# A change to a kernel

A Trainium2 kernel in raw Bass. Each change is traced through the code before it is run; then its result is given, and at the end why.

## The inputs

From the reference program:

~~~python
D_MODEL = 1024
BATCH = 1
SEQ = 256
DEPTH = 1
MOBA_HEADS = 8
MOBA_HEAD_DIM = 64
MOBA_WIDTH = MOBA_HEADS * MOBA_HEAD_DIM
MOBA_BLOCK = 256
MOBA_TOPK = 3
MOBA_QCHUNK = 16
HGRN_HEADS = 4
HGRN_EXPAND = 128
HGRN_HEAD_DIM = 128
HGRN_WIDTH = HGRN_HEADS * HGRN_EXPAND
HGRN_CHUNK = 64
IN_SIZES = (MOBA_WIDTH, MOBA_WIDTH, MOBA_WIDTH,
            HGRN_WIDTH, HGRN_WIDTH, HGRN_WIDTH, HGRN_WIDTH,
            D_MODEL, D_MODEL)
IN_COLS = sum(IN_SIZES)
PEER_HEADS = 8
PEER_NKEYS = 128
PEER_EXPERTS = PEER_NKEYS * PEER_NKEYS
PEER_KEY_DIM = 128
PEER_HALF = PEER_KEY_DIM // 2
PEER_TOPK = 16
PEER_TOKEN_CHUNK = 512
DEEPNORM_ALPHA = (2.0 * DEPTH) ** 0.25
DEEPNORM_BETA = (8.0 * DEPTH) ** -0.25
LN_EPS = 1e-5
RMS_EPS = 1e-6
kernel_name = "hybrid_moba_hgrn2_peer_deepnorm_adaln"
F32 = jnp.float32
_drawn_inputs = setup_inputs
def setup_inputs(seed: int = 0) -> dict:
    key = jax.random.key(seed)
    ks = jax.random.split(key, 20)
    D, L = D_MODEL, DEPTH
    n = jax.random.normal
    return {
        'x': n(ks[0], (BATCH, SEQ, D), F32),
        'c': n(ks[1], (BATCH, D), F32),
        'w_ada': n(ks[2], (L, D, 6 * D), F32) * (0.5 * D ** -0.5),
        'b_ada': n(ks[3], (L, 6 * D), F32) * 0.01,
        'w_in': n(ks[4], (L, D, IN_COLS), F32) * D ** -0.5,
        'w_branch_a': n(ks[5], (L, MOBA_WIDTH, D), F32) * (MOBA_WIDTH ** -0.5 * DEEPNORM_BETA),
        'w_branch_b': n(ks[6], (L, HGRN_WIDTH, D), F32) * (HGRN_WIDTH ** -0.5 * DEEPNORM_BETA),
        'w_out': n(ks[7], (L, D, D), F32) * (D ** -0.5 * DEEPNORM_BETA),
        'hgrn_lb': 1.0 + 0.1 * n(ks[8], (L + 1, HGRN_WIDTH), F32),
        'hgrn_norm_g': 1.0 + 0.01 * n(ks[9], (L, HGRN_WIDTH), F32),
        'ln1_g': 1.0 + 0.01 * n(ks[10], (L, D), F32),
        'ln1_b': 0.01 * n(ks[11], (L, D), F32),
        'peer_wq': n(ks[12], (L, D, PEER_HEADS * PEER_KEY_DIM), F32) * D ** -0.5,
        'peer_subkeys': n(ks[13], (L, PEER_HEADS, 2, PEER_NKEYS, PEER_HALF), F32) * PEER_HALF ** -0.5,
        'peer_u': n(ks[14], (L, PEER_EXPERTS, D), F32) * D ** -0.5,
        'peer_v': n(ks[15], (L, PEER_EXPERTS, D), F32) * DEEPNORM_BETA,
        'ln2_g': 1.0 + 0.01 * n(ks[16], (L, D), F32),
        'ln2_b': 0.01 * n(ks[17], (L, D), F32),
    }
def setup_inputs(seed=0):
    import zlib
    import numpy as np
    out = dict(_drawn_inputs(seed))
    spreads = {}
    factors = {'b_ada': 5.304,
     'hgrn_lb': 23.841,
     'hgrn_norm_g': 200.0,
     'ln1_g': 66.909,
     'ln1_b': 66.349,
     'ln2_g': 194.414,
     'ln2_b': 188.271,
     'w_branch_a': 2.78}
    for name, (base, spread) in spreads.items():
        noise = np.random.default_rng([zlib.crc32(name.encode()), seed]).standard_normal(out[name].shape)
        drawn = base * np.exp(spread * noise) if base else spread * noise
        out[name] = __import__('jax').numpy.asarray(drawn.astype(out[name].dtype))
    for name, factor in factors.items():
        out[name] = (out[name] * factor).astype(out[name].dtype)
    return out
~~~

## The kernel

This version passes the check below. Parts that the changes do not touch are left out, as marked.

~~~python
from contextlib import ExitStack
import concourse.bass as bass
from concourse import mybir
P = 128
F32 = mybir.dt.float32
F32R = mybir.dt.float32r
U32 = mybir.dt.uint32
I32 = mybir.dt.int32
ALU = mybir.AluOpType
ACT = mybir.ActivationFunctionType
AX = mybir.AxisListType.X
T = 256
TT = T // P
D = 1024
KC = D // P
HEADS = 8
DH = 64
HG = 4
CH = 64
NCH = T // CH
NK = 128
PH = 8
TOPK = 16
# ... lines 24 to 32 left out
NG = NK // 2
RING = 4
FIRST = 6
FW = 256 * FIRST
# ... lines 37 to 49 stand in the diff
    return sum(1 for p in OH_AT if p // 2 <= g)
# ... lines 51 to 57 stand in the diff
def used(b, h=1):
    return 2 * (b - FIRST) + h + 1
# ... lines 60 to 62 left out
def ada_at(b):
# ... lines 64 to 68 left out
            out = list(range(first, min(first + n, ADA_TILES)))
        first += n
# ... lines 71 to 77 stand in the diff
            return nc.alloc_sbuf_tensor_at(name, [P] + list(shape), dt, offset=base + 4 * at)
        def sem(name):
            return ctx.enter_context(nc.semaphore(name))
# ... lines 81 to 83 left out
        a_hi = sb("a_hi", 12288, [KC, T], F32R)
        a_lo = sb("a_lo", 14336, [KC, T], F32R)
        SM, AR = 16384, 17344
        small_at = [SM]
        def small(name, n, dt=F32):
            at = small_at[0]
            small_at[0] += -(-n // 8) * 8
            assert small_at[0] <= AR
            return sb(name, at, [n], dt)
        ident = small("ident", P)
# ... lines 94 to 99 left out
        token = small("token", 1)
# ... lines 101 to 121 left out
        std = small("std", TT)
        rstd = small("rstd", TT)
        shift1 = small("shift1", 1)
# ... lines 125 to 130 stand in the diff
        ada1 = [sb(f"ada1_{s}", AR + (0, 8192, 19456)[s], [2, D]) for s in range(CHUNK_SLOTS)]
        lf = sb("lf", AR + 0, [HG * T])
# ... lines 133 to 171 left out
        qpT = sb("qpT", AR + 20480, [PH, T])
        keys = sb("keys", AR + 27648, [PH, 2 * NK])
        R0 = AR + 32768
# ... lines 175 to 200 stand in the diff
        ln2_b = sb("ln2_b", E0 + 4096, [D])
        z2 = sb("z2", E0 + 5120, [TT, D])
        ln1_g = sb("ln1_g", E0 + 7168, [D])
# ... lines 204 to 208 left out
        pw = [bank("pw0"), bank("pw1")]
        pv = [bank("pv0"), bank("pv1")]
        px = [bank("px0"), bank("px1"), bank("px2"), bank("px3")]
        p1 = [pw[1], pv[0], pv[1], px[1], px[2], px[3]]
        def x1_columns(t, k):
            bank = pv[0] if t == 1 and k in (2, 3) else px[2 * t + k // 4]
            return bank[:, (k % 4) * P:(k % 4 + 1) * P]
        def acc_bank(b):
# ... lines 217 to 224 stand in the diff
        piece_used = sem("piece_used")
# ... lines 226 to 270 left out
        score_done, score_used = sem("score_done"), sem("score_used")
        best_ready, gate_exp, gate_ready = sem("best_ready"), sem("gate_exp"), sem("gate_ready")
# ... lines 273 to 279 stand in the diff
        wsplit_hi, wsplit_lo = sem("wsplit_hi"), sem("wsplit_lo")
# ... lines 281 to 285 left out
        block = ctx.enter_context(nc.Block())
# ... lines 287 to 294 stand in the diff
                if m - RING == ADDED:
                    sp.wait_ge(hi_ready, ADDED + 1)
                elif m >= RING:
                    sp.wait_ge(lo_ready, lo_count(m - RING))
                sp.dma_start(raw[:, m % RING], piece_src(m)).then_inc(raw_landed[m % RING], 16)
# ... lines 300 to 302 left out
            def load_ada1(c):
                s = c % CHUNK_SLOTS
                if c >= CHUNK_SLOTS:
                    sp.wait_ge(mod1_ready, c - CHUNK_SLOTS + 1)
# ... lines 307 to 318 left out
            def load_ada(t):
# ... lines 320 to 322 left out
                src = w_ada_d[t * P:(t + 1) * P, 0:ADA_W] if t < KC else ada3_d[c][:, s]
# ... lines 324 to 338 left out
            for b in range(FIRST + 2, NA):
# ... lines 340 to 342 left out
                if b == BRANCH + 2:
                    sp.wait_ge(pv_done, HEADS)
                    sp.dma_start(x_nat[:, :, :], x_d.rearrange("(a p) n -> p a n", p=P)).then_inc(x_landed, 16)
                    sp.dma_start(ln_cols[:, :], ln1_cols_d).then_inc(x_landed, 16)
                    sp.wait_ge(o_done, TT)
                    sp.dma_start(gt1[:, :], b_ada_d[0:1, 2 * D:3 * D].rearrange("a n -> (a n)").partition_broadcast(P)) \
                        .then_inc(gt1_bias_landed, 16)
                if b == WQ:
                    sp.wait_ge(keys_cleared, 1)
# ... lines 352 to 372 stand in the diff
                        sp.wait_ge(piece_used, VP + GT2_ROW)
                    if k >= 2:
                        sp.wait_ge(gt2_summed, k - 1)
                    sp.dma_start(ada2[k % 2][:, :], w_ada_d[k * P:(k + 1) * P, 3 * D:4 * D]).then_inc(ada2_landed[k % 2], 16)
            for half in range(2):
                q = slice(half * 512, (half + 1) * 512)
                sp.wait_ge(z2_scaled, 2 * half + 2)
                sp.dma_start(out_d[0:P, q], z2[:, 0, q]).then_inc(out_done, 16)
            sp.wait_ge(z2_ready, 1)
            sp.dma_start(out_d[P:2 * P, 512:1024], z2[:, 1, 512:1024]).then_inc(out_done, 16)
            sp.wait_ge(z2_scaled, 5)
# ... lines 384 to 386 left out
        def _(pool):
# ... lines 388 to 392 left out
            def split_lo(m):
                pool.wait_ge(hi_ready, m + 1)
                nc.gpsimd.tensor_tensor(w_lo[:, m % RING], raw[:, m % RING], w_hi[:, m % RING].bitcast(F32), ALU.subtract) \
                    .then_inc(lo_ready, 1)
# ... lines 397 to 417 left out
            table = gates_d.rearrange("(n i f) o -> n i (f o)", i=P, n=ZERO_DMAS)
# ... lines 419 to 436 left out
            pool.dma_start(w_lo[:, ADDED % RING], piece_src(ADDED), accum_op=ALU.add).then_inc(lo_added, 16)
            for t in range(TT):
                pool.wait_ge(xn_ready[t], 2 + t)
            pool.dma_start(x1_d.rearrange("(a p) n -> p a n", p=P), x1[:, :, :]).then_inc(x1_spilled, 16)
            clear(14, ZERO_DMAS)
            pool.wait_ge(lo_ready, lo_count(UP - 1))
# ... lines 443 to 455 stand in the diff
            pool.dma_start(ln1_g[:, :], ln1_g_d.partition_broadcast(P)).then_inc(x1_back, 16)
            pool.dma_start(ln1_b[:, :], ln1_b_d.partition_broadcast(P)).then_inc(x1_back, 16)
            pool.dma_start(gt2_b[:, :], b_ada_d[0:1, 5 * D:6 * D].rearrange("a n -> (a n)").partition_broadcast(P)) \
# ... lines 459 to 464 stand in the diff
                pool.wait_ge(zn_ready, half + 1)
                nc.gpsimd.tensor_tensor(z2[:, 0, q], z2[:, 0, q], ln2_g[:, q], ALU.mult).then_inc(z2_scaled, 1)
                pool.wait_ge(z2_scaled, 2 * half + 1)
                nc.gpsimd.tensor_tensor(z2[:, 0, q], z2[:, 0, q], ln2_b[:, q], ALU.add).then_inc(z2_scaled, 1)
            pool.wait_ge(zn_ready, 3)
            nc.gpsimd.tensor_tensor(z2[:, 1, 0:512], z2[:, 1, 0:512], ln2_b[:, 0:512], ALU.add).then_inc(z2_scaled, 1)
        @block.scalar
        def _(act):
            def copy(out, in_, **kw):
                return nc.scalar.activation(out, in_, ACT.Copy, **kw)
# ... lines 475 to 666 left out
            def split_w(v):
                act.wait_ge(w_gated, v + 1)
                if v >= RING:
                    act.wait_ge(piece_used, VP + v - RING + 1)
# ... lines 671 to 709 stand in the diff
                nc.scalar.activation(std[:, t:t + 1], std[:, t:t + 1], ACT.Sqrt).then_inc(std2_ready, 1)
# ... lines 711 to 715 left out
                else:
                    act.wait_ge(rstd_ready, 1)
                    copy(z2[:, 1, 0:512], px[2][:, :], scale=rstd[:, 1:2]).then_inc(zn_ready, 1)
        @block.tensor
        def _(pe):
            def three(out, pairs, start=True, stop=True):
                for x, (lh, ll, rh, rl) in enumerate(pairs):
                    nc.tensor.matmul(out, lh, rh, start=start and x == 0, stop=False)
                    nc.tensor.matmul(out, lh, rl, start=False, stop=False)
                    last = nc.tensor.matmul(out, ll, rh, start=False, stop=stop and x == len(pairs) - 1)
                return last
            def weights(m):
                return w_hi[:, m % RING], w_lo[:, m % RING]
            def columns_piece(m, out, act_chunk=0, chunks=KC, cols=P, halves=None, x_hi=a_hi, x_lo=a_lo):
                hi, lo = (w.rearrange("p (k c) -> p k c", k=chunks) for w in weights(m))
                if halves is not None:
                    for half in range(2):
                        pe.wait_ge(h2_lo_ready, 2 * half + 2)
                        last = three(out, [(hi[:, k], lo[:, k], a_hi[:, k], a_lo[:, k])
                                           for k in range(half * KC // 2, (half + 1) * KC // 2)], start=half == 0, stop=half == 1)
                        if half == 0:
                            keep(3, pw[1])
                    last.then_inc(piece_used, 1)
                    return
                for c in range(cols // P):
                    q = slice(c * P, (c + 1) * P)
                    last = three(out[:, c * T:(c + 1) * T],
                                 [(hi[:, k, q], lo[:, k, q], x_hi[:, act_chunk + k], x_lo[:, act_chunk + k])
                                  for k in range(chunks)])
                last.then_inc(piece_used, 1)
# ... lines 746 to 947 left out
            def u_piece(g, e):
                m = UP + 2 * g + e
                pe.wait_ge(lo_ready, lo_count(m))
                if e == 0:
                    if g < 2:
                        pe.wait_ge(act_took, evac_count(WQ + 2 + g))
                    elif g - 2 < GA_U:
# ... lines 955 to 968 stand in the diff
                for y in range(4):
                    last = nc.tensor.matmul(px[n % 4][:, y * P:(y + 1) * P], oh_i[n % 2][:, y], oh_j[n % 2][:, y],
                                            start=True, stop=True)
                last.then_inc(oh_used, 1)
# ... lines 973 to 975 left out
            for g in range(NG):
                for e in range(2):
                    u_piece(g, e)
                    if 2 * g + e in OH_AT:
                        one_hots(OH_AT.index(2 * g + e))
                if g in SCORES_AFTER:
# ... lines 982 to 994 stand in the diff
                pe.wait_ge(lo_ready, lo_count(VP + v))
                pe.wait_ge(wsplit_lo, v + 1)
            pe.wait_ge(g_lower_taken, OH)
            pe.wait_ge(g_upper_taken, OH)
            for v in range(NK - RING):
# ... lines 1000 to 1002 left out
                last.then_inc(piece_used, 1)
                if v == GT2_ADD:
                    pe.wait_ge(gt2_summed, KC)
                    for half in range(2):
# ... lines 1007 to 1012 stand in the diff
            v_part(NK - RING, 0, (1,))
            v_ready(NK - 1)
            v_part(NK - 1, 0, (0,)).then_inc(y_done, 1)
# ... lines 1016 to 1023 left out
        def _(dve):
# ... lines 1025 to 1033 left out
            def split_lo(m):
                dve.wait_ge(hi_ready, m + 1)
                v.tensor_tensor(w_lo[:, m % RING], raw[:, m % RING], w_hi[:, m % RING].bitcast(F32), ALU.subtract).then_inc(lo_ready, 1)
# ... lines 1037 to 1296 left out
            iota16 = pv[0][:, 0:TOPK]
            def go(ins):
                chain["n"] += 1
                ins.then_inc(dve_chain, 1)
                return chain["n"]
            def need(c):
                dve.wait_ge(dve_chain, c)
            def scored(i):
                return [px[i // 2 % 4][:, (i % 2) * T + a * P:(i % 2) * T + (a + 1) * P] for a in range(2)]
            def upper_half(i):
                s = scored(i)
                if i % 2 == 0:
# ... lines 1309 to 1381 stand in the diff
                    dve.wait_ge(oh_used, n - 1)
                v.tensor_tensor(oh_j[k][:, :, :], iota[:, :].unsqueeze(1).broadcast_to([P, 4, P]),
                                idx[:, 1, t:t + 4].unsqueeze(2).broadcast_to([P, 4, P]), ALU.is_equal)
                for y in range(4):
                    last = v.tensor_scalar(oh_i[k][:, y], iota[:, :], idx[:, 0, t + y:t + y + 1], idx[:, 2, t + y:t + y + 1],
# ... lines 1387 to 1393 stand in the diff
                v.tensor_tensor(w, px[n % 4][:, :].rearrange("p (t j) -> p j t", t=4)[:, 0:rows], w, ALU.mult) \
                    .then_inc(g_lower_taken, 1)
# ... lines 1396 to 1426 stand in the diff
                    dve.wait_ge(piece_used, VP + r - RING + 1)
                v.tensor_tensor(ws_lo[:, r % RING], W[:, r], ws_hi[:, r % RING].bitcast(F32), ALU.subtract).then_inc(wsplit_lo, 1)
            for p in range(m - UP - 3, 2 * NG):
                if p == 2 * NG - 1:
                    for r in range(RING):
# ... lines 1432 to 1438 stand in the diff
                if p in OH_AT:
                    n = OH_AT.index(p)
# ... lines 1441 to 1450 left out
            for r in range(RING, NK):
                if r + 1 < NK:
# ... lines 1453 to 1458 stand in the diff
                    if k == 0:
                        ins = v.tensor_scalar(gt2_acc[:, :], ada2[0][:, :], sc_col[:, 0:1], None, ALU.mult)
                    else:
                        dve.wait_ge(gt2_summed, k)
                        ins = v.scalar_tensor_tensor(gt2_acc[:, :], ada2[k % 2][:, :], sc_col[:, k:k + 1], gt2_acc[:, :],
                                                     ALU.mult, ALU.add)
                    ins.then_inc(gt2_summed, 1)
                if r == GT2_ADD + 4:
                    dve.wait_ge(gt2_done, 1)
                    dve.wait_ge(gt2_bias_landed, 16)
                    for half in range(2):
                        q = slice(half * 512, (half + 1) * 512)
# ... lines 1471 to 1477 stand in the diff
                    link(last)
# ... lines 1479 to 1508 left out
def kernel(**inputs):
# ... lines 1510 to 1516 left out
    def rows(w):
# ... lines 1518 to 1521 left out
    qa, ka, va, hq, hf, hi, hg, ga, gb = np.split(w_in, cuts, axis=1)
    br = [a[k][0].reshape(HG, P, 4, 256).transpose(2, 1, 0, 3).reshape(4, P, 1, 1024) for k in ("w_branch_a", "w_branch_b")]
    w1 = np.concatenate([hf, hq, hi], axis=1).reshape(KC, P, FW)
    ada1, ada3 = (a["w_ada"][0][:, q:q + 2 * D].reshape(D, 2, KC, P).transpose(2, 3, 1, 0) for q in (0, 3 * D))
    ws = np.concatenate([columns(qa), columns(ka), rows(va), rows(hg),
# ... lines 1527 to 1533 stand in the diff
        "w1": w1, "ws": ws, "lb": a["hgrn_lb"].reshape(2, HG, P).transpose(2, 0, 1).reshape(P, 2 * HG),
        "norm_g": a["hgrn_norm_g"][0], "ln1_g": a["ln1_g"][0], "ln1_b": a["ln1_b"][0],
# ... lines 1536 to 1542 stand in the diff
    args = [nc.dram_tensor(k, x.shape, mybir.dt.from_np(x.dtype), kind="ExternalInput").ap() for k, x in arrays.items()]
    args.append(nc.dram_tensor("x1_spill", (T, D), F32).ap())
# ... lines 1545 to 1549 left out
~~~

## The check

Each version is built for the chip and then run in the instruction-level simulator with its race detector on. The run must end, and the outputs must be finite and agree with the reference within bounds. A version can fail by a data race, a semaphore race, a deadlock, NaN or inf, wrong values, a read of memory that it has not written, or a refusal by the build. The simulator fills memory that was never written with NaN and refuses most reads of bytes that still belong to an earlier tile.

## Change 1, to the kernel above

~~~diff
--- before.py
+++ after.py
@@ -37,13 +37,20 @@
 UP = 2 * (NA - FIRST)
 VP = UP + NK
 SCORES_AFTER = (4, 8, 11, 14)
-POOL_PIECES = 26
-EXP_AFTER = (12, 36)
-NORMAL_AT = 74
-INDEX_AFTER = 38
-OH = P // 4
-OH_AT = [82 + 11 * n // 8 for n in range(OH)]
+NS = 32
+TD = T - NS
+T1 = TD - P
+QUADS = P // NS
+POOL_PIECES = 22
+EXP_AFTER = (8, 16, 28, 39)
+NORMAL_AT = 82
+INDEX_AFTER = 42
+OH = T1 // 4
+OH_AT = [90 + 19 * n // 12 for n in range(OH)]
 GA_U = OH_AT[0] // 2
+SUM_AT = [4 + 7 * c // 4 for c in range(NS)]
+GELU_AT = SUM_AT[-1] + 2
+ADD_AT = [GELU_AT + 4 + 7 * c // 4 for c in range(NS)]
 ZERO = 256
 ZERO_DMAS = 16
 def taken(g):
@@ -51,7 +58,8 @@
 ADA_W, ADA_SLOTS = 1024, 4
 ADA_TILES = 3 * KC
 CHUNK_SLOTS = 3
-GT2_ROW, GT2_LOAD, GT2_SUM, GT2_ADD = 60, 70, 72, 112
+GT2_ROW, GT2_LOAD, GT2_SUM, GT2_ADD = 66, 70, 72, 112
+G_ROWS = 4
 ADDED = 2 * (WQ - FIRST) + 1
 def lo_count(m):
     return m + 1 if m < ADDED else m
@@ -71,7 +79,7 @@
     assert first >= ADA_TILES
     return out
 def layer(nc, xT_d, x_d, c_d, ada1_d, ada3_d, w_ada_d, b_cols_d, b_ada_d, w1_d, ws_d, lb_d, norm_g_d, ln1_g_d, ln1_b_d, ln1_cols_d,
-          keys_d, u_d, v_d, ln2_g_d, ln2_b_d, x1_d, gates_d, out_d):
+          keys_d, u_d, v_d, u_rows_d, ln2_g_d, ln2_b_d, x1_d, gates_d, out_d):
     with ExitStack() as ctx:
         base = nc.sbuf_base + (-nc.sbuf_base) % 64
         def sb(name, at, shape, dt=F32):
@@ -125,6 +133,10 @@
         shift = small("shift", 1)
         gsum = small("gsum", TT * PH)
         ginv = small("ginv", TT * PH)
+        sel = small("sel", NS)
+        sp_idx = small("sp_idx", NS, I32)
+        sp_gate = small("sp_gate", NS)
+        sp_w = small("sp_w", NS)
         raw1 = [sb(f"raw1_{s}", AR + 11264 + FW * s, [FW]) for s in range(CHUNK_SLOTS)]
         hi1 = [sb(f"hi1_{s}", AR + 3072 + FW * s, [FW], F32R) for s in range(2)]
         lo1 = [sb(f"lo1_{s}", AR + (6144, 32768)[s], [FW], F32R) for s in range(2)]
@@ -175,26 +187,34 @@
         s_cut = sb("s_cut", R0 + 256, [2, NK])
         cand = sb("cand", R0 + 512, [TOPK, TOPK])
         c_cut = sb("c_cut", R0 + 768, [TOPK * TOPK])
-        eq = sb("eq", R0 + 1024, [2, TOPK, TOPK])
+        top_i = sb("top_i", R0 + 1024, [4, 2, TOPK], U32)
+        pos = sb("pos", R0 + 1152, [4, TOPK], U32)
+        posf = sb("posf", R0 + 1216, [8, TOPK])
         top_v = sb("top_v", R0 + 1536, [2, TOPK])
-        top_i = sb("top_i", R0 + 1568, [2, TOPK], U32)
-        pos = sb("pos", R0 + 1632, [TOPK], U32)
-        posf = sb("posf", R0 + 1680, [2, TOPK])
         best = [sb("best0", R0 + 1712, [PH, TOPK]), sb("best1", R0 + 2816, [PH, TOPK])]
         ij = [sb("ij0", R0 + 1840, [2, PH, TOPK]), sb("ij1", R0 + 2560, [2, PH, TOPK])]
-        gate = [sb("gate0", AR + 126 * T, [PH, TOPK]), sb("gate1", R0 + 2432, [PH, TOPK])]
-        place = sb("place", AR + 127 * T, [PH, TOPK], I32)
+        X0 = AR + NK * TD
+        eq = sb("eq", X0 + 1024, [8, TOPK, TOPK])
+        gate = [sb("gate0", X0 + 3328, [PH, TOPK]), sb("gate1", R0 + 2432, [PH, TOPK])]
+        place = sb("place", X0 + 3456, [PH, TOPK], I32)
+        sp_place = sb("sp_place", X0 + 3584, [P], I32)
+        ident_r = sb("ident_r", X0 + 3840, [P], F32R)
+        h2_rep = sb("h2_rep", X0, [D])
+        rep_hi = sb("rep_hi", X0 + 1024, [KC, QUADS, NS], F32R)
+        rep_lo = sb("rep_lo", X0 + 2048, [KC, QUADS, NS], F32R)
+        sp_acc = sb("sp_acc", X0, [D])
+        sp_row = [sb(f"sp_row{k}", X0 + 1024 * (k + 1), [D]) for k in range(3)]
         place_f = sb("place_f", R0 + 2096, [PH, TOPK])
         zero = sb("zero", AR + 35328, [ZERO])
-        W = sb("W", AR, [NK, T])
+        W = sb("W", AR, [NK, TD])
         oh_i = [sb(f"oh_i{k}", AR + 32768 + 1024 * k, [4, P]) for k in range(2)]
         oh_j = [sb(f"oh_j{k}", AR + 32768 + 1024 * k + 512, [4, P]) for k in range(2)]
-        ws_hi = sb("ws_hi", AR + 32768, [RING, T], F32R)
-        ws_lo = sb("ws_lo", AR + 33792, [RING, T], F32R)
+        ws_hi = sb("ws_hi", AR + 32768, [RING, TD], F32R)
+        ws_lo = sb("ws_lo", AR + 33664, [RING, TD], F32R)
         idx = sb("idx", AR + 34816, [3, P])
-        g_row = sb("g_row", AR + 34816, [RING, P])
+        g_row = sb("g_row", AR + 34560, [2 * G_ROWS, P])
         assert base + 4 * (R0 + 2944) <= nc.sbuf_usable_end
-        E0, E_ROWS = AR, 36
+        E0, E_ROWS = AR, 42
         x1_b = sb("x1_b", E0, [TT, D])
         gt2_b = sb("gt2_b", E0 + 2048, [D])
         ln2_g = sb("ln2_g", E0 + 3072, [D])
@@ -217,8 +237,8 @@
             return p1[b] if b < FIRST else pw[b % 2]
         iota_p = pv[0][:, 0:P]
         top_b = pv[0][:, P:P + TOPK]
-        top_f = pv[0][:, P + TOPK:P + 3 * TOPK].rearrange("p (a k) -> p a k", a=2)
-        pos2 = pv[0][:, P + 3 * TOPK:P + 5 * TOPK].bitcast(U32).rearrange("p (a k) -> p a k", a=2)
+        top_f = pv[0][:, P + TOPK:P + 9 * TOPK].rearrange("p (x k) -> p x k", k=TOPK)
+        pos2 = pv[0][:, P + 9 * TOPK:P + 17 * TOPK].bitcast(U32)
         raw_landed = [sem(f"raw_landed{s}") for s in range(RING)]
         hi_ready, lo_ready = sem("hi_ready"), sem("lo_ready")
         neg_ready, lo_added = sem("neg_ready"), sem("lo_added")
@@ -273,7 +293,10 @@
         zero_ready, zero_landed = sem("zero_ready"), sem("zero_landed")
         idxT_done, idx_ready = sem("idxT_done"), sem("idx_ready")
         scattered = sem("scattered")
-        g_landed = [sem(f"g_landed{s}") for s in range(RING)]
+        g_landed = [sem(f"g_landed{s}") for s in range(2)]
+        sp_named, sp_landed, sp_prod, sp_summed, sp_added = (sem(s) for s in (
+            "sp_named", "sp_landed", "sp_prod", "sp_summed", "sp_added"))
+        sp_row_landed = [sem(f"sp_row_landed{k}") for k in range(3)]
         u_out, u_gated, w_gated = sem("u_out"), sem("u_gated"), sem("w_gated")
         oh_ready, oh_used, g_lower_taken, g_upper_taken = (sem(s) for s in (
             "oh_ready", "oh_used", "g_lower_taken", "g_upper_taken"))
@@ -287,8 +310,10 @@
         def piece_src(m):
             if m < UP:
                 return ws_d[m // 2][:, (m % 2) * 1024:(m % 2 + 1) * 1024]
-            src, r = (u_d, m - UP) if m < VP else (v_d, m - VP)
-            return src[r // 2][:, (r % 2) * 1024:(r % 2 + 1) * 1024]
+            if m < VP:
+                r = m - UP
+                return u_d[r // 2][:, (r % 2) * 1024:(r % 2 + 1) * 1024]
+            return v_d[m - VP]
         @block.sync
         def _(sp):
             def load_piece(m):
@@ -352,21 +377,29 @@
                     for half in range(2):
                         q = slice(half * DH, (half + 1) * DH)
                         sp.dma_start(keys[q, :, half * NK:(half + 1) * NK], keys_d[q]).then_inc(keys_landed, 16)
-            def load_gates(r):
-                if r >= RING:
-                    sp.wait_ge(w_gated, r - RING + 1)
-                sp.dma_start(g_row[:, r % RING], gates_d[r * P * P:(r + 1) * P * P].rearrange("(i t) o -> i (t o)", i=P)) \
-                    .then_inc(g_landed[r % RING], 16)
+            def load_gates(n):
+                if n >= 2:
+                    sp.wait_ge(w_gated, G_ROWS * (n - 1))
+                q = slice(n * G_ROWS * P, (n + 1) * G_ROWS * P)
+                sp.dma_start(g_row[:, (n % 2) * G_ROWS:(n % 2 + 1) * G_ROWS].rearrange("p r t -> p (r t)"),
+                             gates_d.rearrange("(i f) o -> i (f o)", i=P)[:, q]).then_inc(g_landed[n % 2], 16)
             for m in range(UP, VP + NK):
+                if m == UP + 2 * INDEX_AFTER + 2:
+                    sp.wait_ge(sp_named, 1)
+                    sp.wait_ge(gate_ready, 2 * TT)
+                    for k in range(QUADS):
+                        q = slice(k * NS, (k + 1) * NS)
+                        sp.dma_start(sp_idx[q, :], sp_place[T1:P, q]).then_inc(sp_landed, 16)
+                        sp.dma_start(sp_gate[q, :], gate[1][T1:P, :, :].rearrange("p h k -> p (h k)")[:, q]).then_inc(sp_landed, 16)
                 if m == VP:
                     sp.wait_ge(scattered, 16 * PH * TOPK)
-                    sp.wait_ge(oh_ready, OH)
-                    for r in range(RING):
-                        load_gates(r)
+                    sp.wait_ge(oh_used, OH)
+                    for n in range(2):
+                        load_gates(n)
                 load_piece(m)
                 r = m - VP
-                if r >= RING:
-                    load_gates(r)
+                if r >= 2 * G_ROWS and r % G_ROWS == 0:
+                    load_gates(r // G_ROWS)
                 if GT2_LOAD <= r < GT2_LOAD + 4 * KC and (r - GT2_LOAD) % 4 == 0:
                     k = (r - GT2_LOAD) // 4
                     if k == 0:
@@ -443,13 +476,31 @@
             for m in range(UP, UP + POOL_PIECES):
                 split_lo(m)
             pool.wait_ge(zero_landed, 16 * ZERO_DMAS)
-            pool.wait_ge(gate_ready, 1)
             for h in range(PH):
+                if h % 4 == 0:
+                    pool.wait_ge(gate_ready, h // 4 + 1)
                 if h:
                     pool.wait_ge(scattered, 16 * TOPK * h)
                 for k in range(TOPK):
                     nc.gpsimd.indirect_dma_start(gates_d, bass.IndirectOffsetOnAxis(ap=place[:, h, k:k + 1], axis=0),
                                                  gate[0][:, h, k:k + 1], None, compute_op=ALU.add).then_inc(scattered, 16)
+            def fetch(table, x):
+                nc.gpsimd.indirect_dma_start(sp_row[x % 3][:, :], None, table, bass.IndirectOffsetOnAxis(
+                    ap=sp_idx[:, x % NS:x % NS + 1], axis=0)).then_inc(sp_row_landed[x % 3], 16)
+            def fetched(x):
+                pool.wait_ge(sp_row_landed[x % 3], 16 * (x // 3 + 1))
+            pool.wait_ge(scattered, 16 * TOPK * PH)
+            pool.wait_ge(sp_landed, 32 * QUADS)
+            pool.wait_ge(idx_ready, 3)
+            for c in range(NS + 2):
+                if c < NS:
+                    if c >= 3:
+                        pool.wait_ge(sp_summed, c - 2)
+                    fetch(u_rows_d, c)
+                if c >= 2:
+                    fetched(c - 2)
+                    nc.gpsimd.tensor_tensor(sp_row[(c - 2) % 3][:, :], sp_row[(c - 2) % 3][:, :], h2_rep[:, :], ALU.mult) \
+                        .then_inc(sp_prod, 1)
             pool.wait_ge(piece_used, VP + E_ROWS)
             pool.wait_ge(x1_spilled, 16)
             pool.dma_start(x1_b[:, :, :], x1_d.rearrange("(a p) n -> p a n", p=P)).then_inc(x1_back, 16)
@@ -459,6 +510,12 @@
                 .then_inc(gt2_bias_landed, 16)
             pool.dma_start(ln2_g[:, :], ln2_g_d.partition_broadcast(P)).then_inc(end_landed, 16)
             pool.dma_start(ln2_b[:, :], ln2_b_d.partition_broadcast(P)).then_inc(end_landed, 16)
+            pool.wait_ge(sp_summed, NS)
+            v_rows = v_d.rearrange("j i d -> (j i) d")
+            for c in range(NS):
+                if c >= 3:
+                    pool.wait_ge(sp_added, c - 1)
+                fetch(v_rows, NS + c)
             pool.wait_ge(end_landed, 32)
             for half in range(2):
                 q = slice(half * 512, (half + 1) * 512)
@@ -671,39 +728,53 @@
                 copy(ws_hi[:, v % RING], W[:, v]).then_inc(wsplit_hi, 1)
             def take_upper(n):
                 act.wait_ge(oh_used, n + 1)
-                row, t = OH_AT[n] // 2 * 2, T - 4 * n - 4
+                row, t = OH_AT[n] // 2 * 2, TD - 4 * n - 4
                 copy(W[:, row:NK, t:t + 4], px[n % 4][:, :].rearrange("p (t j) -> p j t", t=4)[:, row:NK]) \
                     .then_inc(g_upper_taken, 1)
             for g in range(NG):
                 if g == 8:
                     act.wait_ge(x1_spilled, 16)
                 if g == NG - 1:
-                    act.wait_ge(scattered, 16 * PH * TOPK)
                     for r in range(RING):
                         split_w(r)
                 split_hi(UP + 2 * g + 4)
                 if g == INDEX_AFTER + 1:
                     act.wait_ge(idxT_done, 1)
                     copy(idx[:, :, :], pv[1][:, 0:3 * P].rearrange("p (a t) -> p a t", a=3)).then_inc(idx_ready, 1)
+                    act.wait_ge(idxT_done, 2)
+                    for half in range(2):
+                        copy(h2_rep[:, half * 512:(half + 1) * 512], px[2 + half][:, :]).then_inc(idx_ready, 1)
                 if 2 * g in OH_AT:
                     take_upper(OH_AT.index(2 * g))
                 act.wait_ge(piece_used, UP + 2 * g + 2)
-                src = pw[g % 2][:, :].rearrange("p (j t) -> p j t", j=2)
-                left = T - 4 * taken(g)
+                src = pw[g % 2][:, 0:2 * TD].rearrange("p (j t) -> p j t", j=2)
+                left = TD - 4 * taken(g)
                 last = nc.scalar.activation(W[:, 2 * g:2 * g + 2, 0:left], src[:, :, 0:left], ACT.Gelu)
-                if left < T:
-                    last = nc.scalar.activation(src[:, :, left:T], src[:, :, left:T], ACT.Gelu)
+                if left < TD:
+                    last = nc.scalar.activation(src[:, :, left:TD], src[:, :, left:TD], ACT.Gelu)
                 last.then_inc(u_out, 1)
                 split_hi(UP + 2 * g + 5)
                 if 2 * g + 1 in OH_AT:
                     take_upper(OH_AT.index(2 * g + 1))
-                for t in range(TT):
-                    if g == EXP_AFTER[t]:
-                        act.wait_ge(best_ready, t + 1)
-                        nc.scalar.activation(gate[t][:, :], gate[t][:, :], ACT.Exp).then_inc(gate_exp, 1)
+                for n in range(2 * TT):
+                    if g == EXP_AFTER[n]:
+                        h = slice(n % 2 * 4, n % 2 * 4 + 4)
+                        act.wait_ge(best_ready, n + 1)
+                        if n == 3:
+                            copy(ident_r[:, :], ident[:, :])
+                            for wide, part in ((rep_hi, a_hi), (rep_lo, a_lo)):
+                                copy(wide[:, :, :, :], part[:, :, TD:T].unsqueeze(2).broadcast_to([P, KC, QUADS, NS]))
+                        nc.scalar.activation(gate[n // 2][:, h], gate[n // 2][:, h], ACT.Exp).then_inc(gate_exp, 1)
             for v in range(NK - RING):
                 split_hi(VP + v + RING)
                 split_w(v + RING)
+                if v in SUM_AT:
+                    c = SUM_AT.index(v)
+                    act.wait_ge(sp_prod, c + 1)
+                    copy(sp_row[c % 3][:, :], sp_row[c % 3][:, :], accum_out=sp_w[:, c:c + 1]).then_inc(sp_summed, 1)
+                if v == GELU_AT:
+                    act.wait_ge(sp_summed, NS)
+                    nc.scalar.activation(sp_w[:, :], sp_w[:, :], ACT.Gelu).then_inc(sp_summed, 1)
             nc.scalar.activation(warm[:, :], ones_col[:, :], ACT.Sqrt)
             for t in range(TT):
                 act.wait_ge(var2_ready, t + 1)
@@ -955,14 +1026,26 @@
                         pe.wait_ge(u_out, g - 1)
                     else:
                         pe.wait_ge(u_gated, g - 1 - GA_U)
-                columns_piece(m, pw[g % 2][:, e * T:(e + 1) * T])
+                hi, lo = (w.rearrange("p (k c) -> p k c", k=KC) for w in weights(m))
+                three(pw[g % 2][:, e * TD:(e + 1) * TD], [(hi[:, k], lo[:, k], a_hi[:, k, 0:TD], a_lo[:, k, 0:TD])
+                                                          for k in range(KC)]).then_inc(piece_used, 1)
             def transposed():
-                pe.wait_ge(gate_ready, 2)
+                pe.wait_ge(gate_ready, 2 * TT)
                 for a, src in enumerate((ij[1][:, 0], ij[1][:, 1], gate[1][:, :, :])):
                     last = nc.tensor.transpose(pv[1][:, a * P:(a + 1) * P], src.rearrange("p h k -> p (h k)"), ident[:, :])
                 last.then_inc(idxT_done, 1)
+            def repeated():
+                pe.wait_ge(gate_exp, 2 * TT)
+                pe.wait_ge(score_used, TT * PH)
+                for k in range(KC):
+                    out = px[2 + k // 4][:, (k % 4) * P:(k % 4 + 1) * P]
+                    for x, part in enumerate((rep_hi, rep_lo)):
+                        last = nc.tensor.matmul(out, part[:, k].rearrange("p q t -> p (q t)"), ident_r[:, :], start=x == 0, stop=x == 1)
+                last.then_inc(idxT_done, 1)
             def one_hots(n):
                 pe.wait_ge(oh_ready, n + 1)
+                if n == 2:
+                    pe.wait_ge(idx_ready, 3)
                 if n >= 4:
                     pe.wait_ge(g_lower_taken, n - 3)
                     pe.wait_ge(g_upper_taken, n - 3)
@@ -982,13 +1065,14 @@
                     scores(4 + SCORES_AFTER.index(g))
                 if g == INDEX_AFTER:
                     transposed()
+                    repeated()
             def v_part(v, t, halves=(0, 1)):
                 m = VP + v
                 hi, lo = weights(m)
-                q = slice(t * P, (t + 1) * P)
+                q = slice(P * t, (P, TD)[t])
                 for x, (l, r) in enumerate(((ws_hi, hi), (ws_hi, lo), (ws_lo, hi))):
                     for half in halves:
-                        last = nc.tensor.matmul(px[2 * t + half][:, :], l[:, v % RING, q], r[:, half * 512:(half + 1) * 512],
+                        last = nc.tensor.matmul(px[2 * t + half][0:(P, T1)[t], :], l[:, v % RING, q], r[:, half * 512:(half + 1) * 512],
                                                 start=v == 0 and x == 0, stop=v == NK - 1 and x == 2)
                 return last
             def v_ready(v):
@@ -1007,6 +1091,10 @@
                         last = nc.tensor.matmul(pw[half][:, :], ones_pp[:, :], gt2_acc[:, half * 512:(half + 1) * 512],
                                                 start=True, stop=True)
                     last.then_inc(gt2_done, 1)
+            pe.wait_ge(sp_named, 1)
+            pe.wait_ge(sp_added, NS + 1)
+            for half in range(2):
+                nc.tensor.matmul(px[2 + half][T1:P, :], sel[:, :], sp_acc[:, half * 512:(half + 1) * 512], start=True, stop=True)
             for v in range(NK - RING, NK - 1):
                 v_ready(v)
                 v_part(v, 0, (0,))
@@ -1309,73 +1397,82 @@
                     dve.wait_ge(score_done, i // 2 + 1)
                 at["first"] = [go(v.max(top_v[:, a, 0:8], s[a])) for a in range(2)]
                 need(at["first"][0])
-                v.max_index(top_i[:, 0, 0:8], top_v[:, 0, 0:8], s[0])
+                v.max_index(top_i[:, i % 4, 0, 0:8], top_v[:, 0, 0:8], s[0])
                 at["cut"] = go(v.match_replace(s_cut[:, 0], top_v[:, 0, 0:8], s[0], NEG))
             def lower_half(i):
                 s = scored(i)
                 need(at["first"][1])
-                v.max_index(top_i[:, 1, 0:8], top_v[:, 1, 0:8], s[1])
+                v.max_index(top_i[:, i % 4, 1, 0:8], top_v[:, 1, 0:8], s[1])
                 v.match_replace(s_cut[:, 1], top_v[:, 1, 0:8], s[1], NEG).then_inc(score_used, 1)
                 need(at["cut"])
                 second = go(v.max(top_v[:, 0, 8:16], s_cut[:, 0]))
                 need(second)
-                v.max_index(top_i[:, 0, 8:16], top_v[:, 0, 8:16], s_cut[:, 0])
+                v.max_index(top_i[:, i % 4, 0, 8:16], top_v[:, 0, 8:16], s_cut[:, 0])
             def candidates(i):
                 dve.wait_ge(score_used, i + 1)
                 second = go(v.max(top_v[:, 1, 8:16], s_cut[:, 1]))
                 need(second)
                 moved = go(v.tensor_copy(top_b, top_v[:, 1]))
-                found = go(v.max_index(top_i[:, 1, 8:16], top_v[:, 1, 8:16], s_cut[:, 1]))
+                found = go(v.max_index(top_i[:, i % 4, 1, 8:16], top_v[:, 1, 8:16], s_cut[:, 1]))
                 need(moved)
+                at["found"] = found
                 at["made"] = go(v.tensor_tensor(cand[:, :, :], top_v[:, 0].unsqueeze(2).broadcast_to([P, TOPK, TOPK]),
                                                 top_b.unsqueeze(1).broadcast_to([P, TOPK, TOPK]), ALU.add))
-                need(found)
-                at["named"] = go(v.tensor_copy(top_f, top_i[:, :, :]))
             def best_eight(i):
                 flat = cand[:, :, :].rearrange("p a b -> p (a b)")
                 need(at["made"])
                 first = go(v.max(best[i // PH][:, i % PH, 0:8], flat))
                 need(first)
-                v.max_index(pos[:, 0:8], best[i // PH][:, i % PH, 0:8], flat)
+                v.max_index(pos[:, i % 4, 0:8], best[i // PH][:, i % PH, 0:8], flat)
                 at["cut"] = go(v.match_replace(c_cut[:, :], best[i // PH][:, i % PH, 0:8], flat, NEG))
             def next_eight(i):
                 need(at["cut"])
                 second = go(v.max(best[i // PH][:, i % PH, 8:16], c_cut[:, :]))
                 need(second)
-                found = go(v.max_index(pos[:, 8:16], best[i // PH][:, i % PH, 8:16], c_cut[:, :]))
-                need(found)
-                v.tensor_single_scalar(pos2[:, 0], pos[:, :], 4, op=ALU.logical_shift_right)
-                halves = go(v.tensor_single_scalar(pos2[:, 1], pos[:, :], TOPK - 1, op=ALU.bitwise_and))
+                at["found"] = go(v.max_index(pos[:, i % 4, 8:16], best[i // PH][:, i % PH, 8:16], c_cut[:, :]))
+            def places():
+                two = pos2.rearrange("p (h a k) -> p h a k", h=4, a=2)
+                need(at["found"])
+                v.tensor_single_scalar(two[:, :, 0], pos[:, :, :], 4, op=ALU.logical_shift_right)
+                halves = go(v.tensor_single_scalar(two[:, :, 1], pos[:, :, :], TOPK - 1, op=ALU.bitwise_and))
+                at["named"] = go(v.tensor_copy(top_f, top_i[:, :, :, :].rearrange("p h a k -> p (h a) k")))
                 need(halves)
-                at["places"] = go(v.tensor_copy(posf[:, :, :], pos2))
-            def names(i):
+                at["places"] = go(v.tensor_copy(posf[:, :, :], pos2.rearrange("p (x k) -> p x k", k=TOPK)))
+            full = [P, 8, TOPK, TOPK]
+            def matches():
                 need(at["places"])
-                full = [P, 2, TOPK, TOPK]
-                hit = go(v.tensor_tensor(eq[:, :, :, :], posf[:, :, :].unsqueeze(3).broadcast_to(full),
-                                         iota16.unsqueeze(1).unsqueeze(1).broadcast_to(full), ALU.is_equal))
+                at["hit"] = go(v.tensor_tensor(eq[:, :, :, :], posf[:, :, :].unsqueeze(3).broadcast_to(full),
+                                               iota16.unsqueeze(1).unsqueeze(1).broadcast_to(full), ALU.is_equal))
+            def keyed():
                 need(at["named"])
-                need(hit)
-                key = go(v.tensor_tensor(eq[:, :, :, :], eq[:, :, :, :], top_f.unsqueeze(2).broadcast_to(full), ALU.mult))
-                need(key)
-                at["last"] = go(v.tensor_reduce(ij[i // PH][:, :, i % PH], eq[:, :, :, :], AX, ALU.add))
+                need(at["hit"])
+                at["key"] = go(v.tensor_tensor(eq[:, :, :, :], eq[:, :, :, :], top_f.unsqueeze(2).broadcast_to(full), ALU.mult))
+            def names(t, n):
+                need(at["key"])
+                at["last"] = go(v.tensor_reduce(ij[t][:, :, 4 * n:4 * n + 4].rearrange("p a h k -> p h a k"),
+                                                eq[:, :, :, :].rearrange("p (h a) k c -> p h a k c", a=2), AX, ALU.add))
             at = {}
-            steps = (upper_half, lower_half, candidates, best_eight, next_eight, names)
-            def gates(t):
+            steps = (upper_half, lower_half, candidates, best_eight, next_eight)
+            def gates(t, n):
+                h = slice(4 * n, 4 * n + 4)
                 need(at["last"])
-                v.tensor_tensor(gate[t][:, :, :], best[t][:, :, :], best[t][:, :, 0:1].broadcast_to([P, PH, TOPK]), ALU.subtract) \
+                v.tensor_tensor(gate[t][:, h], best[t][:, h], best[t][:, h, 0:1].broadcast_to([P, 4, TOPK]), ALU.subtract) \
                     .then_inc(best_ready, 1)
                 if t == 0:
-                    need(go(v.tensor_scalar(place_f[:, :, :], ij[0][:, 0], float(P), token[:, 0:1], ALU.mult, ALU.add)))
-                    v.scalar_tensor_tensor(place[:, :, :], ij[0][:, 1], float(P * P), place_f[:, :, :], ALU.mult, ALU.add)
-            def normal(t):
-                q = slice(t * PH, (t + 1) * PH)
-                dve.wait_ge(gate_exp, t + 1)
-                need(go(v.tensor_reduce(gsum[:, q], gate[t][:, :, :], AX, ALU.add)))
+                    need(go(v.tensor_scalar(place_f[:, h], ij[0][:, 1, h], float(P), token[:, 0:1], ALU.mult, ALU.add)))
+                    v.scalar_tensor_tensor(place[:, h], ij[0][:, 0, h], float(P * P), place_f[:, h], ALU.mult, ALU.add)
+                elif n == 1:
+                    v.scalar_tensor_tensor(sp_place[:, :].rearrange("p (h k) -> p h k", h=PH), ij[1][:, 1], float(P), ij[1][:, 0],
+                                           ALU.mult, ALU.add).then_inc(sp_named, 1)
+            def normal(t, n):
+                h, q = slice(4 * n, 4 * n + 4), slice(t * PH + 4 * n, t * PH + 4 * n + 4)
+                dve.wait_ge(gate_exp, 2 * t + n + 1)
+                need(go(v.tensor_reduce(gsum[:, q], gate[t][:, h], AX, ALU.add)))
                 need(go(v.reciprocal(ginv[:, q], gsum[:, q])))
-                v.tensor_tensor(gate[t][:, :, :], gate[t][:, :, :], ginv[:, q].unsqueeze(2).broadcast_to([P, PH, TOPK]),
+                v.tensor_tensor(gate[t][:, h], gate[t][:, h], ginv[:, q].unsqueeze(2).broadcast_to([P, 4, TOPK]),
                                 ALU.mult).then_inc(gate_ready, 1)
             def one_hots(n):
-                k, t = n % 2, P - 4 * n - 4
+                k, t = n % 2, T1 - 4 * n - 4
                 if n == 0:
                     dve.wait_ge(idx_ready, 1)
                 if n >= 2:
@@ -1387,7 +1484,7 @@
                                            ALU.is_equal, ALU.mult)
                 last.then_inc(oh_ready, 1)
             def take_lower(n):
-                rows, t = OH_AT[n] // 2 * 2, T - 4 * n - 4
+                rows, t = OH_AT[n] // 2 * 2, TD - 4 * n - 4
                 dve.wait_ge(g_upper_taken, n + 1)
                 dve.wait_ge(u_out, OH_AT[n] // 2)
                 w = W[:, 0:rows, t:t + 4]
@@ -1396,31 +1493,46 @@
             def gate_u(g):
                 dve.wait_ge(u_out, g + 1)
                 dve.wait_ge(g_upper_taken, taken(g))
-                w = W[:, 2 * g:2 * g + 2, T - 4 * taken(g):T]
-                v.tensor_tensor(w, pw[g % 2][:, :].rearrange("p (j t) -> p j t", j=2)[:, :, T - 4 * taken(g):T], w, ALU.mult) \
+                w = W[:, 2 * g:2 * g + 2, TD - 4 * taken(g):TD]
+                v.tensor_tensor(w, pw[g % 2][:, 0:2 * TD].rearrange("p (j t) -> p j t", j=2)[:, :, TD - 4 * taken(g):TD], w, ALU.mult) \
                     .then_inc(u_gated, 1)
             dve.wait_ge(zero_landed, 16 * ZERO_DMAS)
-            for i in range(PH):
+            v.tensor_reduce(sel[:, :], ident[:, :].rearrange("p (q t) -> p t q", q=QUADS), AX, ALU.add)
+            for i in range(PH - 1):
                 for step in steps:
                     step(i)
-            gates(0)
-            upper_half(PH)
-            lower_half(PH)
+                if i == 3:
+                    places()
+                    matches()
+                    keyed()
+                    names(0, 0)
+                    gates(0, 0)
+                if i == 5:
+                    normal(0, 0)
             dve.wait_ge(lo_ready, lo_count(UP + POOL_PIECES - 1))
             m = UP + POOL_PIECES
-            for i in range(PH, TT * PH):
-                for n, step in enumerate(steps):
+            for i in range(PH - 1, TT * PH):
+                for step in steps:
                     split_lo(m)
                     m += 1
-                    if i > PH or n > 1:
-                        step(i)
-                    if i == PH and n == 1:
-                        normal(0)
-            gates(1)
+                    step(i)
+                if i == PH:
+                    normal(0, 1)
+                if i % 4 == 3:
+                    t, n = i // PH, i // 4 % 2
+                    split_lo(m)
+                    places()
+                    matches()
+                    split_lo(m + 1)
+                    keyed()
+                    split_lo(m + 2)
+                    m += 3
+                    names(t, n)
+                    gates(t, n)
             def gate_w(r):
-                dve.wait_ge(g_landed[r % RING], 16 * (r // RING + 1))
+                dve.wait_ge(g_landed[r // G_ROWS % 2], 16 * (r // G_ROWS // 2 + 1))
                 dve.wait_ge(u_out, r // 2 + 1)
-                v.tensor_tensor(W[:, r, 0:P], W[:, r, 0:P], g_row[:, r % RING], ALU.mult).then_inc(w_gated, 1)
+                v.tensor_tensor(W[:, r, 0:P], W[:, r, 0:P], g_row[:, r % (2 * G_ROWS)], ALU.mult).then_inc(w_gated, 1)
             def split_w(r):
                 dve.wait_ge(wsplit_hi, r + 1)
                 if r >= RING:
@@ -1432,7 +1544,8 @@
                         split_w(r)
                 split_lo(UP + p + 3)
                 if p == NORMAL_AT:
-                    normal(1)
+                    normal(1, 0)
+                    normal(1, 1)
                 if p == OH_AT[0] - 3:
                     one_hots(0)
                     one_hots(1)
@@ -1453,6 +1566,20 @@
                     gate_w(r + 1)
                 split_lo(VP + r)
                 split_w(r)
+                if r in ADD_AT:
+                    c = ADD_AT.index(r)
+                    x = NS + c
+                    row = sp_row[x % 3]
+                    if c == 0:
+                        dve.wait_ge(sp_summed, NS + 1)
+                        v.tensor_tensor(sp_w[:, :], sp_w[:, :], sp_gate[:, :], ALU.mult).then_inc(sp_added, 1)
+                    dve.wait_ge(sp_added, c + 1)
+                    dve.wait_ge(sp_row_landed[x % 3], 16 * (x // 3 + 1))
+                    if c == 0:
+                        ins = v.tensor_scalar(sp_acc[:, :], row[:, :], sp_w[:, 0:1], None, ALU.mult)
+                    else:
+                        ins = v.scalar_tensor_tensor(sp_acc[:, :], row[:, :], sp_w[:, c:c + 1], sp_acc[:, :], ALU.mult, ALU.add)
+                    ins.then_inc(sp_added, 1)
                 if GT2_SUM <= r < GT2_SUM + 4 * KC and (r - GT2_SUM) % 4 == 0:
                     k = (r - GT2_SUM) // 4
                     dve.wait_ge(ada2_landed[k % 2], 16 * (k // 2 + 1))
@@ -1471,7 +1598,7 @@
                         ins = v.tensor_tensor(gt2_b[:, q], pw[half][:, :], gt2_b[:, q], ALU.add)
                     ins.then_inc(gt2_added, 1)
                     dve.wait_ge(gt2_added, 1)
-                if r == E_ROWS + 16:
+                if r == 88:
                     dve.wait_ge(x1_back, 48)
                     for t in range(TT):
                         last = v.tensor_tensor(x1_b[:, t], x1_b[:, t], ln1_g[:, :], ALU.mult)
@@ -1527,7 +1654,8 @@
                          columns(ga), columns(gb), np.concatenate(br, axis=2).reshape(4, P, 2048),
                          rows(a["w_out"][0]), columns(a["peer_wq"][0])])
     u = a["peer_u"][0].reshape(P, NG, 2, KC, P).transpose(1, 4, 2, 3, 0).reshape(NG, P, 2048)
-    v = a["peer_v"][0].reshape(P, NG, 2 * D).transpose(1, 0, 2)
+    v = a["peer_v"][0].reshape(P, NK, D).transpose(1, 0, 2)
+    u_rows = a["peer_u"][0].reshape(P, NK, D).transpose(1, 0, 2).reshape(NK * P, D)
     arrays = {
         "xT": a["x"][0].T, "x": a["x"][0], "c": a["c"][0].reshape(KC, P).T, "ada1": ada1, "ada3": ada3, "w_ada": a["w_ada"][0][:, 2 * D:],
         "b_cols": a["b_ada"][0, 0:2 * D].reshape(2, KC, P).transpose(2, 1, 0).reshape(P, 2 * KC), "b_ada": a["b_ada"],
@@ -1536,7 +1664,7 @@
         "ln1_cols": np.concatenate([y.reshape(KC, P).T for y in (a["ln1_b"][0], a["ln1_g"][0], a["b_ada"][0, 3 * D:4 * D],
                                                                  a["b_ada"][0, 4 * D:5 * D])], axis=1),
         "keys": a["peer_subkeys"][0].transpose(1, 3, 0, 2).reshape(P, PH, NK),
-        "u": u, "v": v, "ln2_g": a["ln2_g"][0], "ln2_b": a["ln2_b"][0],
+        "u": u, "v": v, "u_rows": u_rows, "ln2_g": a["ln2_g"][0], "ln2_b": a["ln2_b"][0],
     }
     arrays = {"in_" + k: np.ascontiguousarray(x) for k, x in arrays.items()}
     nc = bacc.Bacc("TRN2", target_bir_lowering=False, num_devices=1)
~~~

### Trace

1. Hunks in order.
   - Constants: TD=224, T1=96, OH=24, OH_AT 90..126, E_ROWS 42, G_ROWS 4.
   - `layer` gains `u_rows_d`; smalls `sel`, `sp_idx`, `sp_gate`, `sp_w` added.
   - Layout: `W` shrinks, an X0 region appears, and `g_row`, `ws_lo`, `top_i`, `pos`, `posf` and `eq` move.
   - PSUM `top_f` and `pos2` widen; `g_landed` has two slots; the `sp_*` semaphores are new.
   - SP: `sp_idx`/`sp_gate` copies, grouped gate loads, `oh_used` wait.
   - Pool: half-wise scatter, U and V row gathers, products.
   - ACT: four Exps, replicated h2, sums, Gelu.
   - PE: `repeated`, 96-row outputs, the `sel` matmul.
   - DVE: four heads batched, new places, `sp_acc`. Host: v and u_rows layout.

2. Layout. X0 = AR+128·224 = AR+28672, and R0 = X0+4096.
   - `W` ends at X0. `h2_rep` covers X0..1023, `eq` 1024..3071, `gate0` 3328, `place` 3456, `sp_place` 3584, `ident_r` 3840..3967.
   - `keys` ends at AR+29696 = X0+1024, so it meets `h2_rep` but not `eq`. `h2_rep` is written after `idxT_done` 2, and `repeated` first waits `score_used` 16, so keys are dead.
   - `ws_lo` ends at 33664+896 = 34560, exactly where `g_row` starts. No growth past R0+2944. The sum of the small tensors cannot be formed from the printed lines.

3. Do gathered rows land on live data? `sp_row0..2` cover X0+1024..4095: `rep_hi`, `rep_lo`, `gate0`, `place`, `sp_place`, `ident_r`. Pool waits all of `scattered`, `sp_landed` 128 and `idx_ready` 3. Those end respectively the `gate0`/`place` reads, the `sp_place` reads and the PE reads. `rep_hi` over `eq` follows `best_ready` 4, issued after `need(at["last"])`. Every neighbour is covered.

4. Row slots.
   - U: trip c=3 waits `sp_summed` 1, so row 0 is summed; c=31 waits 29, which is row 28, same slot. `fetched(x)` expects 16·(x//3+1) with one DMA in flight per slot.
   - V: x=32..34 follow `sp_summed` 32. c=3 (x=35, slot 2) waits `sp_added` 2, and row x=32 was consumed by the second increment. c=31 waits 30, covering add 28.
   - `sp_acc` over `h2_rep` follows `sp_summed` 33, hence all products. `sp_gate` has landed by then, through Pool, `sp_prod` and ACT.

5. Mathematics. The new `place` is i·16384+j·128+t, and the loader takes `(i f)` with i on partitions and f=(j,t): agreement. `sp_place` = j·128+i matches both host tables, each transposed to (j,i). In `matches`, `keyed` and `names`, x=(h,a) indexes `posf`, `top_f` and `eq` alike. `sel[p,t]` is 1 where p%32==t, so the final matmul sums the four quadrants. The fourth free dimension in the reduce input remains a small build question; it is contiguous, and the Trainium skill names a 4-D tensor layout.

6. PSUM. `repeated` puts four groups per bank, each finished before the next start flag clears bits. `one_hots(2)` waits `idx_ready` 3 before reusing px[2]. The `sel` output uses partitions 96..127 while `v_part(…,1)` uses 0..95. The Trainium skill's PSUM page makes the cleared region bank × quadrant, so the start flag leaves the running sums alone. `keyed` and `matches` have one PSUM input each. `pos2` ends at column 400.

7. Head-phase progress. DVE does no splits in i=0..6. `normal(0,0)` waits ACT at g=8, needing pieces up to 17, inside Pool's 22. Then i=7 consumes UP+22..29 and i=8 30..34; `normal(0,1)` waits g=16, which needs pieces up to 33. The phase ends at UP+75; `best_ready` 4 precedes ACT g=39's need. At p=82, piece 85 is split and then `normal(1,*)` runs; PE after g=42 (piece 85) and SP before UP+86 are both satisfied.

8. Can SP's `oh_used` 24 at VP lock up? ACT g=62 starts with `split_hi(VP)` and stalls until SP proceeds. PE's last one-hot follows piece 126, needing `u_gated` 17 (gate_u(61)) and `oh_ready` 24. ACT g=61 gives `u_out` 62 and then `take_upper(21)` at 123. DVE at p=123 can therefore do `take_lower(21)`. The lines calling `gate_u` and the later `one_hots` are left out; with gate_u(61) at p=123 the chain advances. No printed line makes a cycle.

9. Gate rows. n=2 waits `w_gated` 4, n=31 waits 120. `gate_w(8)` expects `g_landed[0]` 32. SP issues n=2 after VP+8, which needs only the split of VP+4; DVE needs it at r=7. Rows slot r%8 agree.

10. What does `g_row` overwrite? n=0 covers R0+1792..2303 and n=1 R0+2304..2815. The second covers `gate1` (2432..2559) and `ij1`.
   - PE's reads of them end at `idxT_done`, upstream of the one-hots.
   - The four `sp_gate` DMAs also read `gate1`, yet SP itself never waits `sp_landed`; only Pool does. Is that write-after-read ordered?
   - Between them, SP loads 42 pieces and waits `lo_ready` for the first 38 of them, downstream of `raw_landed` on the same queue. The Trainium skill's DMA page says each engine's increment lands after every earlier write from that engine, and a 128-partition load uses all 16. Each early copy's write, hence its read, is over by then. The bytes are safe on the chip; whether the race detector credits this ordering is not shown.

11. Sums and adds. SUM_AT runs 4..58, Gelu at 60, ADD_AT 64..118, before the PE wait after v=123. ACT v=60 first splits W row 64, waiting `piece_used` VP+61; DVE has finished `split_w(60)` by then. DVE r=64 then meets `sp_summed` 33. Pool issues the x1 loads before any V gather, so DVE r=88 is served.

12. E_ROWS: 42·224 = 9408 exceeds the 9216 floats old 36·256 gave. For GT2, piece 70's own load already waits for row 66's split, and the stated wait is rows 0..65. The hidden address of `ada2` is not decided here.

13. Weighing: no certain fault on the printed lines. The riskiest access is the second `g_row` load over `gate1`, closed by the intervening `raw_landed` chain rather than a direct wait. The forecast is a pass, with a reported data race as the main alternative and a stall at `oh_used` behind it.

Verdict before the run: it passes the check (chance of passing: 62 in 100).

### Result

The version failed with a data race.

~~~text
RaceCondition: Single-core race (core 0)
READ(W_171) without proper synchronization with prior op WRITE(W_171) which is DVE instruction #901, but this READ is only synchronized with DVE instructions through #898.
Prior Instruction I-12545 : DVE TensorTensor wait:S[u_out]>=63 out=[dt.float32@W_171_set+128:[[28672, 128], [224, 126], [1, 4]]] in=[dt.float32@px3_set:[[512, 128], [1, 126], [128, 4]], dt.float32@W_171_set+128:[[28672, 128], [224, 126], [1, 4]]] op=AluOpType.mult  update:S[g_lower_taken]++1
Current Instruction I-12547 : DVE TensorTensor wait:S[wsplit_hi]>=1 out=[dt.float32r@ws_lo_177_set:[[896, 128], [1, 224]]] in=[dt.float32@W_171_set:[[28672, 128], [1, 224]], dt.float32@ws_hi_176_set:[[896, 128], [1, 224]]] op=AluOpType.subtract  update:S[wsplit_lo]++1
Prior Instruction Traceback:
  File
~~~

## Trying a fix

The prior write, DVE #901 (I-12545), has W offset 128, 126 rows and `u_out` 63: `take_lower(23)`, as `OH_AT[23]` is 126. The reader, I-12547, is `split_w(0)`, synchronized only through DVE #898; the traceback is cut. At g=63 ACT runs `split_w(0..3)` before `take_upper(23)`, for which `take_lower(23)` waits. So `ws_hi` for rows 0 to 3 copies columns 128 to 131 ungated, and `wsplit_hi` 1 cannot cover the later write. The new `OH_AT` line set this off; its predecessor ended at 124, inside g=62. The last one-hot must return there. A `g_lower_taken` wait before ACT's splits would deadlock, because `take_upper(23)` follows them. A step of 3/2 ends at 90+34=124 and leaves the start and `GA_U` alone.

~~~diff
--- before.py
+++ after.py
@@ -47,5 +47,5 @@
 INDEX_AFTER = 42
 OH = T1 // 4
-OH_AT = [90 + 19 * n // 12 for n in range(OH)]
+OH_AT = [90 + 3 * n // 2 for n in range(OH)]
 GA_U = OH_AT[0] // 2
 SUM_AT = [4 + 7 * c // 4 for c in range(NS)]
~~~

ACT takes group 23 at g=62, and DVE gates it at p=124, likely ahead of the left-out `gate_w(0)`, as in the passing kernel; `w_gated` then carries that write to both splits. The 24 positions stay distinct and are sparser than the old 11/8 step. SP's `oh_used` 24 now follows piece 124, before ACT needs VP. No space moves. The later V gathers, `sp_acc` and the `ada2` overlay may still hide a fault, so a pass is likely but not sure. Chance of passing: 72 in 100.

The patched version passed the check.

The pass confirms that closing the one-hot schedule at 124 orders the last gating before the first splits; the patched version was not run on a chip. It cures the fault and adds no wait. It gives up only the wider spacing of `19 * n // 12`. "The last one-hot must return there" is too strong: an end at 123, in g=61, also precedes those splits. That `gate_w(0)` comes later rests on left-out lines. Nor do the printed lines put `oh_used` 24 "before ACT needs VP": ACT opens g=62 with `split_hi(VP)` and may wait there until SP has passed that wait.

## Why change 1 failed

A read needs a wait that covers the earlier write, and when one engine issues both it still needs such a wait or an explicit drain between them; the message applies this to two DVE instructions, and the Trainium skill's VectorE page agrees that the engine's own order is not enough. Before the change, `take_upper` of the last group ran in g=62, ahead of ACT's first `split_w`, so the write could come before the `w_gated` and `wsplit_hi` chain, likely through the left-out `gate_w` calls.

Chip (not run): the order itself gives `ws_hi` of rows 0 to 3 pre-gate values, which `ws_lo` only roughly makes up. Staleness of the reported read is unsettled: the page measured it at a writer's tail, while row 0 is the write's head.

The trace in hindsight. Step 8 holds for the deadlock that it asks about, but it stopped short of the fault. It computed its way to `take_upper(21)` at 123 and concluded that "the chain advances". It asked only whether the engines stall, and did not run n=23, at 126 by step 1's own range, through ACT's g=63, where `split_w(r)` is printed before `take_upper`.

No step set the one-hot schedule against the first splits of `W`; step 11 checked later splits only.

Step 13's "no certain fault on the printed lines" was false: the printed waits and the ACT order suffice to show it. The race ranked there, `g_row` over `gate1`, was not the one reported. The patched version keeps those loads and the SP copies as they were and passes the simulator's race detector. The `oh_used` wait also stays, without a deadlock.

To carry over. When a schedule list is retimed, run its entries, the last above all, through every engine's loop, and check that each entry's writes precede the semaphore chain of the first read that needs them, a read on the same VectorE queue included.
